# A change to a kernel

A Trainium2 kernel in Tile. Each change is traced through the code before it is run; then its result is given, and at the end why.

## The reference

~~~python
import jax, jax.numpy as jnp
from jax import lax
import numpy as np
D_MODEL = 2048
BATCH = 1
SEQ = 512
DEPTH = 1
D_HGRN = D_MODEL // 2
HGRN_HEAD_DIM = 128
HGRN_HEADS = D_HGRN // HGRN_HEAD_DIM
D_CONV = D_MODEL - D_HGRN
D_MIX = D_HGRN + D_CONV
CONV_WIDTH = 3
CHUNK = 64
D_FF = -(-8 * D_MODEL // (3 * 256)) * 256
EPS = 1e-6
SPLIT_SIZES = (D_HGRN, D_HGRN, D_HGRN, D_HGRN, D_HGRN, D_CONV, D_CONV, D_CONV)
D_IN_PROJ = sum(SPLIT_SIZES)
SPLIT_OFFSETS = [int(o) for o in np.cumsum(SPLIT_SIZES)[:-1]]
kernel_name = "bidir_hgrn2_shortconv_hybrid"
def _rmsnorm(x, w):
    x32 = x.astype(jnp.float32)
    y = x32 * lax.rsqrt(jnp.mean(x32 * x32, axis=-1, keepdims=True) + EPS)
    return (y * w.astype(jnp.float32)).astype(x.dtype)
def _lower_bounds(lb_param):
    c = jnp.cumsum(jax.nn.softmax(lb_param.astype(jnp.float32), axis=0), axis=0)
    return c - c[0:1]
def _chunk_recurrence(q, k, v, log_f):
    bsz, s, h, dk = q.shape
    dv = v.shape[-1]
    n = s // CHUNK
    def to_chunks(t):
        return t.reshape(bsz, n, CHUNK, h, t.shape[-1]).transpose(1, 0, 3, 2, 4)
    mask = jnp.tril(jnp.ones((CHUNK, CHUNK), dtype=bool))[:, :, None]
    def step(state, inp):
        qi, ki, vi, gi = inp
        b = jnp.cumsum(gi, axis=-2)
        o_inter = jnp.einsum('bhck,bhkv->bhcv', qi * jnp.exp(b), state)
        diff = b[..., :, None, :] - b[..., None, :, :]
        decay = jnp.exp(jnp.where(mask, diff, -jnp.inf))
        scores = jnp.einsum('bhtk,bhsk,bhtsk->bhts', qi, ki, decay)
        o_intra = jnp.einsum('bhts,bhsv->bhtv', scores, vi)
        b_last = b[..., -1:, :]
        new_state = state * jnp.exp(b_last)[..., 0, :, None] + jnp.einsum(
            'bhck,bhcv->bhkv', ki * jnp.exp(b_last - b), vi)
        return new_state, o_inter + o_intra
    state0 = jnp.zeros((bsz, h, dk, dv), jnp.float32)
    _, o = lax.scan(step, state0, (to_chunks(q), to_chunks(k), to_chunks(v), to_chunks(log_f)))
    return o.transpose(1, 0, 3, 2, 4).reshape(bsz, s, h, dv)
def _hgrn2_mixer(q_pre, fz_fwd, fz_bwd, i_pre, gate, lb_f, lb_b, norm_w):
    bsz, s, _ = q_pre.shape
    def heads(t):
        return t.reshape(bsz, s, HGRN_HEADS, HGRN_HEAD_DIM).astype(jnp.float32)
    q = jax.nn.silu(heads(q_pre))
    v = heads(i_pre)
    def gates(fz, lb):
        lb = lb.reshape(HGRN_HEADS, HGRN_HEAD_DIM)
        log_f = jnp.logaddexp(jnp.log(lb), jnp.log1p(-lb) + jax.nn.log_sigmoid(heads(fz)))
        return -jnp.expm1(log_f), log_f
    k_f, g_f = gates(fz_fwd, lb_f)
    k_b, g_b = gates(fz_bwd, lb_b)
    o_fwd = _chunk_recurrence(q, k_f, v, g_f)
    flip = lambda t: jnp.flip(t, axis=1)
    o_bwd = flip(_chunk_recurrence(flip(q), flip(k_b), flip(v), flip(g_b)))
    o = _rmsnorm(o_fwd + o_bwd, norm_w.reshape(HGRN_HEADS, HGRN_HEAD_DIM))
    o = o.reshape(bsz, s, D_HGRN) * jax.nn.silu(gate.astype(jnp.float32))
    return o.astype(q_pre.dtype)
def _short_conv_mixer(b_gate, c_gate, h, conv_w):
    u = c_gate * h
    rhs = conv_w[:, None, :].astype(u.dtype)
    y = lax.conv_general_dilated(u, rhs, window_strides=(1,), padding=((1, 1),),
                                 dimension_numbers=('NWC', 'WIO', 'NWC'),
                                 feature_group_count=D_CONV)
    return b_gate * y
def setup_inputs(seed: int = 0) -> dict:
    key = jax.random.key(seed)
    ks = jax.random.split(key, 12)
    f32 = jnp.float32
    nrm = lambda k, shape, fan_in: jax.random.normal(k, shape, f32) * (fan_in ** -0.5)
    return {
        "x": jax.random.normal(ks[0], (BATCH, SEQ, D_MODEL), f32),
        "attn_norm_w": 1.0 + 0.02 * jax.random.normal(ks[1], (DEPTH, D_MODEL), f32),
        "w_in": nrm(ks[2], (DEPTH, D_MODEL, D_IN_PROJ), D_MODEL),
        "lb_fwd": 0.1 * jax.random.normal(ks[3], (DEPTH, D_HGRN), f32),
        "lb_bwd": 0.1 * jax.random.normal(ks[4], (DEPTH, D_HGRN), f32),
        "hgrn_norm_w": 1.0 + 0.02 * jax.random.normal(ks[5], (DEPTH, D_HGRN), f32),
        "conv_w": nrm(ks[6], (DEPTH, CONV_WIDTH, D_CONV), CONV_WIDTH),
        "w_out": nrm(ks[7], (DEPTH, D_MIX, D_MODEL), D_MIX),
        "ffn_norm_w": 1.0 + 0.02 * jax.random.normal(ks[8], (DEPTH, D_MODEL), f32),
        "w_gate_up": nrm(ks[9], (DEPTH, D_MODEL, 2 * D_FF), D_MODEL),
        "w_down": nrm(ks[10], (DEPTH, D_FF, D_MODEL), D_FF),
        "final_norm_w": 1.0 + 0.02 * jax.random.normal(ks[11], (D_MODEL,), f32),
    }
def reference(x, attn_norm_w, w_in, lb_fwd, lb_bwd, hgrn_norm_w, conv_w, w_out,
              ffn_norm_w, w_gate_up, w_down, final_norm_w):
    lbs_f = _lower_bounds(lb_fwd)
    lbs_b = _lower_bounds(lb_bwd)
    for l in range(DEPTH):
        h = _rmsnorm(x, attn_norm_w[l])
        proj = jnp.einsum('bsd,de->bse', h, w_in[l])
        q_pre, fz_f, fz_b, i_pre, gate, b_gate, c_gate, h_conv = jnp.split(proj, SPLIT_OFFSETS, axis=-1)
        y_rec = _hgrn2_mixer(q_pre, fz_f, fz_b, i_pre, gate, lbs_f[l], lbs_b[l], hgrn_norm_w[l])
        y_conv = _short_conv_mixer(b_gate, c_gate, h_conv, conv_w[l])
        mixed = jnp.concatenate([y_rec, y_conv], axis=-1)
        x = x + jnp.einsum('bse,ed->bsd', mixed, w_out[l])
        h2 = _rmsnorm(x, ffn_norm_w[l])
        g, u = jnp.split(jnp.einsum('bsd,df->bsf', h2, w_gate_up[l]), 2, axis=-1)
        x = x + jnp.einsum('bsf,fd->bsd', jax.nn.silu(g) * u, w_down[l])
    return _rmsnorm(x, final_norm_w)
_drawn_inputs = setup_inputs
def setup_inputs(seed=0):
    import zlib
    import numpy as np
    out = dict(_drawn_inputs(seed))
    spreads = {}
    factors = {'hgrn_norm_w': 7.588, 'ffn_norm_w': 4.744, 'final_norm_w': 2.903}
    for name, (base, spread) in spreads.items():
        noise = np.random.default_rng([zlib.crc32(name.encode()), seed]).standard_normal(out[name].shape)
        drawn = base * np.exp(spread * noise) if base else spread * noise
        out[name] = __import__('jax').numpy.asarray(drawn.astype(out[name].dtype))
    for name, factor in factors.items():
        out[name] = (out[name] * factor).astype(out[name].dtype)
    return out
~~~

## The kernel

This version passes the check below.

~~~python
import math
from contextlib import ExitStack
import concourse.bass as bass
import concourse.tile as tile
from concourse import mybir
F32 = mybir.dt.float32
F32R = mybir.dt.float32r
I32 = mybir.dt.int32
AF = mybir.ActivationFunctionType
ALU = mybir.AluOpType
PSUM = bass.MemoryType.PSUM
DRAM = bass.MemoryType.DRAM
P = 128
T = 512
DM = 2048
KT = DM // P
NH = 8
NCV = 8
DFF = 5632
FT = DFF // P
EPS = 1e-6
KBLOCKS = [16, 16, 12]
H = T // 2
QW = 8 * P
PRE = 10
RAWB, HLB = 4, 5
SPN, TPN, HPN = 39, 8, 18
C_ATT, C_LBF, C_LBB, C_HN, C_CV, C_FFN, C_FIN = 0, 16, 24, 32, 40, 64, 80
NSM = 96
def vap(t, off, dims):
    a = t[:]
    return bass.AP(a.tensor, a.offset + off, [list(a.ap[0])] + [list(d) for d in dims])
class K:
    def __init__(self, ctx, tc):
        self.tc, self.nc, self.ctx = tc, tc.nc, ctx
        self.n = 0
        self.const = self.pool(ctx, "const", 1)
        self.wp = self.pool(ctx, "wp", 3)
        self.dp = self.pool(ctx, "dp", 1, DRAM)
    def pool(self, ctx, name, bufs, space=None, **kw):
        if space is not None:
            kw["space"] = space
        return ctx.enter_context(self.tc.tile_pool(name=name, bufs=bufs, **kw))
    def nm(self, s):
        self.n += 1
        return f"{s}_{self.n}"
    def slot(self, dt=F32, pool=None):
        return (pool or self.tp).tile([P, T], dt, tag="s", name=self.nm("s"))
    def bank(self, tag):
        return self.ps.tile([P, T], F32, tag=tag, name=self.nm(tag), bufs=self.banks[tag])
    def constants(self, small):
        nc = self.nc
        c = self.const
        self.mhalf = c.tile([P, 4], F32, name="mhalf")
        nc.vector.memset(self.mhalf, -0.5)
        warm = c.tile([P, 4], F32, name="warm")
        nc.scalar.activation(warm, self.mhalf, AF.Sigmoid)
        self.sm = c.tile([P, NSM], F32, name="sm")
        nc.scalar.dma_start(out=self.sm, in_=small)
        self.ones = c.tile([P, P], F32, name="ones")
        nc.gpsimd.memset(self.ones, 1.0)
        self.ident = c.tile([P, P], F32, name="ident")
        self.block_diag(self.ident, 1)
    def block_diag(self, e, B):
        nc = self.nc
        n = P // B
        nc.gpsimd.affine_select(e, self.ones, [[-B, n], [0, B]], ALU.is_ge, 0.0, 0, 1)
        nc.gpsimd.affine_select(e, e, [[B, n], [0, B]], ALU.is_ge, 0.0, B - 1, -1)
    def rec_constants(self, pool):
        nc = self.nc
        self.masks = []
        prev = self.ident
        for lb in range(7):
            if lb < 6:
                e = pool.tile([P, P], F32, tag="eq", name=f"eq{lb}", bufs=2)
                self.block_diag(e, 2 << lb)
            else:
                e = self.ones
            m = pool.tile([P, P], I32, name=f"mask{lb}")
            nc.vector.tensor_tensor(out=m, in0=e, in1=prev, op=ALU.subtract)
            self.masks.append(m)
            prev = e
        d = pool.tile([P, 16], F32, name="lb_d")
        lb = self.sm[:, C_LBF:C_LBF + 16]
        nc.vector.tensor_tensor(out=d, in0=lb, in1=lb, op=ALU.subtract)
        base = pool.tile([P, 16], F32, name="lb_base")
        nc.vector.memset(base, math.e)
        ex = pool.tile([P, 16], F32, name="lb_e")
        nc.gpsimd.tensor_tensor(out=ex, in0=base, in1=d, op=ALU.pow)
        rs = pool.tile([P, 16], F32, name="lb_r")
        nc.vector.reciprocal(out=rs, in_=ex)
        nc.vector.tensor_tensor(out=ex, in0=ex, in1=rs, op=ALU.mult)
        self.lb = pool.tile([P, 16], F32, name="lb")
        nc.vector.tensor_tensor(out=self.lb, in0=ex, in1=ex, op=ALU.subtract)
        self.omlb = pool.tile([P, 16], F32, name="omlb")
        nc.vector.tensor_scalar(out=self.omlb, in0=self.lb, scalar1=-1.0, scalar2=1.0,
                                op0=ALU.mult, op1=ALU.add)
    def sub(self, out, a, b):
        self.nc.vector.tensor_tensor(out=out, in0=a, in1=b, op=ALU.subtract)
    def add(self, out, a, b):
        self.nc.vector.tensor_tensor(out=out, in0=a, in1=b, op=ALU.add)
    def mul(self, out, a, b):
        self.nc.vector.tensor_tensor(out=out, in0=a, in1=b, op=ALU.mult)
    def split(self, hi, lo, src):
        self.nc.scalar.copy(hi, src)
        self.sub(lo, src, hi.bitcast(F32))
    def split_scaled(self, hi, lo, src, w):
        self.nc.scalar.activation(hi, src, AF.Copy, scale=w)
        self.nc.vector.scalar_tensor_tensor(out=lo, in0=src, scalar=w, in1=hi.bitcast(F32),
                                            op0=ALU.mult, op1=ALU.subtract)
    def hl(self, src, w=None, pool=None):
        pool = pool or self.sp
        hi, lo = self.slot(F32R, pool), self.slot(F32R, pool)
        if w is None:
            self.split(hi, lo, src)
        else:
            self.split_scaled(hi, lo, src, w)
        return hi, lo
    def load(self, dram, n=DM, pieces=1):
        raw = self.wp.tile([P, DM], F32, tag="raw", name=self.nm("raw"), bufs=RAWB)
        c = n // pieces
        for i in range(pieces):
            s = slice(i * c, (i + 1) * c)
            self.nc.sync.dma_start(out=raw[:, s], in_=dram[:, s])
        return raw
    def wsplit(self, src, n=QW, pieces=1):
        hi = self.wp.tile([P, QW], F32R, tag="hi", name=self.nm("hi"), bufs=HLB)
        lo = self.wp.tile([P, QW], F32R, tag="lo", name=self.nm("lo"), bufs=HLB)
        c = n // pieces
        for i in range(pieces):
            s = slice(i * c, (i + 1) * c)
            self.split(hi[:, s], lo[:, s], src[:, s])
        return hi, lo
    def weights(self, dram, n=DM, pieces=1):
        raw = self.load(dram, n, pieces)
        p = max(1, pieces * QW // n)
        return [self.wsplit(raw[:, c:min(c + QW, n)], min(QW, n - c), p) for c in range(0, n, QW)]
    def mm3(self, out, ahi, alo, bhi, blo, start, stop, **kw):
        mm = self.nc.tensor.matmul
        mm(out, ahi, bhi, start=start, stop=False, **kw)
        mm(out, ahi, blo, start=False, stop=False, **kw)
        mm(out, alo, bhi, start=False, stop=stop, **kw)
    def gemm(self, ws, act, t0=0, tn=T, tick=None):
        ps = self.bank("g")
        n = len(act)
        for k in range(n):
            hi, lo = ws[k // 8]
            s = slice((k % 8) * P, (k % 8 + 1) * P)
            ah, al = act[k]
            self.mm3(ps[:, :tn], hi[:, s], lo[:, s], ah[:, t0:t0 + tn], al[:, t0:t0 + tn],
                     k == 0, k == n - 1)
            if tick and k in (3, 7, 11, 15):
                tick()
        return ps
    def rstd(self, sq, n, tn=T):
        for r in self.rstd_steps(sq, n, tn):
            pass
        return r
    def rstd_steps(self, sq, n, tn=T):
        nc = self.nc
        g = tn // P
        ps = self.bank("m")
        for i in range(g):
            nc.tensor.matmul(ps[:, i:i + 1], sq[:, i * P:(i + 1) * P], self.ones[:, 0:1],
                             start=True, stop=True)
        ms = self.const.tile([P, 4], F32, tag="rs_ms", name=self.nm("ms"), bufs=2)
        nc.vector.tensor_scalar(out=ms[:, :g], in0=ps[:, :g], scalar1=1.0 / n, scalar2=EPS,
                                op0=ALU.mult, op1=ALU.add)
        rc = self.const.tile([P, 4], F32, tag="rs_rc", name=self.nm("rc"), bufs=2)
        nc.gpsimd.tensor_tensor(out=rc[:, :g], in0=ms[:, :g], in1=self.mhalf[:, :g], op=ALU.pow)
        diag = self.slot()
        nc.vector.tensor_tensor(
            out=vap(diag, 0, [[P, g], [1, P]]), in0=vap(self.ident, 0, [[0, g], [1, P]]),
            in1=vap(rc, 0, [[1, g], [0, P]]), op=ALU.mult)
        yield
        pb = self.bank("m")
        nc.tensor.matmul(pb[:, :tn], self.ones, diag[:, :tn], start=True, stop=True)
        yield rc, pb
    def stationary(self, Kt, B):
        kc = self.slot()
        self.nc.scalar.copy(vap(kc, 0, [[2 * B, T // (2 * B)], [B, 2], [1, B]]),
                            vap(Kt, 0, [[2 * B, T // (2 * B)], [T + B, 2], [1, B]]))
        return kc
    def recurrence(self, q, Kt, T1, V, res):
        nc = self.nc
        rp = self.rp
        Qt = rp.tile([P, 2, T], F32, tag="Q", name=self.nm("Q"))
        self.mul(Qt[:, 0, :], q, T1[:, 1, :])
        self.mul(Qt[:, 1, :], q, T1[:, 0, :])
        A = rp.tile([P, 4, T], F32, tag="A", name=self.nm("A"))
        kd = self.slot()
        self.add(kd, Kt[:, 0, :], Kt[:, 1, :])
        self.mul(kd, kd, q)
        kc = self.stationary(Kt, 1)
        yield
        yield
        dc = self.bank("m")
        for g in range(4):
            nc.tensor.matmul(dc[:, g:g + 1], kd[:, g * P:(g + 1) * P], self.ones[:, 0:1],
                             start=True, stop=True)
        Ad = vap(A, 0, [[T + P, 4], [1, P]])
        self.mul(Ad, vap(self.ident, 0, [[0, 4], [1, P]]), vap(dc, 0, [[1, 4], [0, P]]))
        Tl, n = T1, T
        for lb in range(9):
            B = 1 << lb
            if B < P:
                ps = self.bank("r")
                for g in range(4):
                    dims = [[2 * B, P // (2 * B)], [T + B, 2], [1, B]]
                    nc.tensor.matmul(ps[:, g * P:(g + 1) * P], kc[:, g * P:(g + 1) * P],
                                     vap(Qt, g * P, dims), start=True, stop=True)
            elif B == P:
                ps = self.bank("r")
                for g in range(4):
                    d = g % 2
                    t = g ^ 1
                    nc.tensor.matmul(ps[:, g * P:(g + 1) * P], Kt[:, d, g * P:(g + 1) * P],
                                     Qt[:, 1 - d, t * P:(t + 1) * P], start=True, stop=True)
            else:
                for d in range(2):
                    ps = self.bank("r")
                    tq = 256 * (1 - d)
                    for j in range(2):
                        s = 2 * d + j
                        nc.tensor.matmul(ps[:, j * 256:(j + 1) * 256],
                                         Kt[:, d, s * P:(s + 1) * P],
                                         Qt[:, 1 - d, tq:tq + 256], start=True, stop=True)
                    nc.scalar.copy(A[:, 2 * d:2 * d + 2, tq:tq + 256],
                                   vap(ps, 0, [[256, 2], [1, 256]]))
                break
            np_ = T // (2 * B)
            kap = vap(Kt, 0, [[T + B, 2], [2 * B, np_], [1, B]])
            self.mul(kap, kap, vap(Tl, 1, [[n - 1, 2], [2, np_], [0, B]]))
            if 2 * B < P:
                kc = self.stationary(Kt, 2 * B)
            qb = vap(Qt, 0, [[2 * B, np_], [1, B]])
            self.mul(qb, qb, vap(Tl, n + 1, [[2, np_], [0, B]]))
            qf = vap(Qt, T + B, [[2 * B, np_], [1, B]])
            self.mul(qf, qf, vap(Tl, 0, [[2, np_], [0, B]]))
            if B < P:
                Tn = rp.tile([P, 2, n // 2], F32, tag=f"T{n // 2}", name=self.nm("T"))
                self.mul(Tn, vap(Tl, 0, [[n, 2], [2, n // 2]]), vap(Tl, 1, [[n, 2], [2, n // 2]]))
                Tl, n = Tn, n // 2
                nc.vector.copy_predicated(Ad, vap(self.masks[lb], 0, [[0, 4], [1, P]]),
                                          vap(ps, 0, [[P, 4], [1, P]]))
            else:
                nc.scalar.copy(vap(A, P, [[1280, 2], [384, 2], [1, P]]),
                               vap(ps, 0, [[256, 2], [128, 2], [1, P]]))
            yield
        yield "free"
        po = self.bank("r")
        for s in range(4):
            nc.tensor.matmul(po, V[s], A[:, s, :], start=(s == 0), stop=(s == 3))
        res.append(po)
def body(tc, xT, small, wi, wp, wo, wg, wd, out):
    with ExitStack() as ctx:
        k = K(ctx, tc)
        k.constants(small)
        k.sp = k.pool(ctx, "sp", SPN)
        k.tp = k.pool(ctx, "tp", TPN)
        k.ps = k.pool(ctx, "ps", 1, PSUM)
        k.banks = {"g": 4, "r": 3, "m": 1}
        x1d = k.dp.tile([KT, P, T], F32, name="x1d")
        pre = k.dp.tile([PRE, P, T], F32, name="pre")
        xnd = k.dp.tile([KT, P, H], F32, name="xnd")
        md = k.dp.tile([KT, P, T], F32, name="md")
        hd = k.dp.tile([FT, P, T], F32, name="hd")
        with tc.manual_schedule(engines={mybir.EngineType.PE}):
            mhl = mixer(k, ctx, xT, wi, wp, md)
        xn, forms = out_proj(k, xT, mhl, wo, x1d, xnd, pre, wg)
        with tc.manual_schedule(engines={mybir.EngineType.PE}):
            gate_up(k, forms, pre, wg, hd)
        down(k, hd, x1d, wd, out)
def mixer(k, ctx, xT, wi, wp, md):
    nc = k.nc
    rctx = ExitStack()
    k.rp = k.pool(rctx, "rp", 1)
    k.rec_constants(k.rp)
    sm = k.sm
    col = lambda i: sm[:, i:i + 1]
    hT = []
    raw = [k.wp.tile([P, DM], F32, tag="raw", name=k.nm("raw"), bufs=RAWB) for _ in range(2)]
    w0 = []
    for kt in range(KT):
        xs = k.slot()
        nc.sync.dma_start(out=xs, in_=xT[kt])
        if kt % 2 == 0:
            j = kt // 2
            s = slice((j % 4) * T, (j % 4 + 1) * T)
            nc.sync.dma_start(out=raw[j // 4][:, s], in_=wi[0, j // 4, :, s])
        hT.append(k.hl(xs, col(C_ATT + kt)))
        if kt % 2 == 0:
            if kt % 4 == 0:
                w0.append([k.wp.tile([P, QW], F32R, tag=t, name=k.nm(t), bufs=HLB) for t in ("hi", "lo")])
            d = slice((j % 2) * T, (j % 2 + 1) * T)
            k.split(w0[-1][0][:, d], w0[-1][1][:, d], raw[j // 4][:, s])
    pending = []
    free = []
    def tick():
        if pending:
            got = next(pending[0], "end")
            if got == "end":
                pending.pop(0)
            free.append(got)
    def values_mm(w, first):
        if first:
            pss = [k.bank(t) for t in "rrrg"]
            order = [(kt, t) for kt in range(KT) for t in range(4)]
        else:
            two = [k.bank("g") for _ in range(2)]
            pss = [two[t // 2] for t in range(4)]
            order = [(kt, t) for t in range(4) for kt in range(KT)]
        outs = [pss[t][:, o:o + 256] for t in range(4) for o in [0 if first else (t % 2) * 256]]
        for i, (kt, t) in enumerate(order):
            hi, lo = w[kt // 4]
            e = slice((kt % 4) * 256, (kt % 4 + 1) * 256)
            s = slice(t * P, (t + 1) * P)
            k.mm3(outs[t], hT[kt][0][:, s], hT[kt][1][:, s], hi[:, e], lo[:, e],
                  kt == 0, kt == KT - 1)
            if i % 8 == 7:
                tick()
        return outs
    def values(pss):
        vs = []
        for t in range(4):
            v = k.rp.tile([P, 256], F32, tag="v", name=k.nm("v"), bufs=8)
            nc.scalar.activation(v, pss[t], AF.Copy, scale=rk[:, t:t + 1])
            vs.append(v)
        return vs
    def proj_mm(i):
        return k.gemm(k.weights(wp[i]), hT, tick=tick)
    def evac(ps, pool=None):
        z = k.slot(pool=pool)
        k.mul(z, ps, R)
        return z
    def proj(i, pool=None):
        return evac(proj_mm(i), pool)
    psv = values_mm(w0, True)
    ps0 = [proj_mm(0)]
    ssum = k.slot(pool=k.sp)
    for kt in range(KT):
        xs = k.slot()
        nc.sync.dma_start(out=xs, in_=xT[kt])
        if kt == 0:
            nc.scalar.activation(ssum, xs, AF.Square)
        else:
            nc.scalar.activation(xs, xs, AF.Square)
            k.add(ssum, ssum, xs)
    ps0.append(proj_mm(1))
    rcol, rps = k.rstd(ssum, DM)
    R = k.slot(pool=k.sp)
    nc.scalar.copy(R, rps)
    rk = k.rp.tile([P, 4], F32, name="rk")
    nc.vector.tensor_copy(out=rk, in_=rcol)
    V = values(psv)
    mixed = {}
    mhl = []
    def again(i):
        if i in mixed:
            m = mixed[i]
        else:
            m = k.slot()
            nc.sync.dma_start(out=m, in_=md[i])
        return k.hl(m, pool=k.hp if i < 9 else None)
    def keep(i, m):
        if i >= KT - 2:
            mixed[i] = m
        else:
            nc.sync.dma_start(out=md[i], in_=m)
    def head_rest(h, q, Kt, T1, vs, get_gt):
        res = []
        yield from k.recurrence(q, Kt, T1, vs, res)
        o = k.slot()
        nc.scalar.copy(o, res[0])
        sq = k.slot()
        nc.scalar.activation(sq, o, AF.Square)
        yield
        for r in k.rstd_steps(sq, P):
            if r is None:
                yield
        k.mul(o, o, r[1])
        nc.vector.scalar_tensor_tensor(out=o, in0=o, scalar=col(C_HN + h), in1=get_gt[0],
                                       op0=ALU.mult, op1=ALU.mult)
        keep(h, o)
    for h in range(NH):
        hh = (h % 2) * P
        vs = [v[:, hh:hh + P] for v in V]
        q = evac(ps0[0], k.sp) if h == 0 else proj(4 * h, k.sp)
        s = k.slot()
        nc.scalar.activation(s, q, AF.Sigmoid)
        k.mul(q, q, s)
        z0 = evac(ps0[1]) if h == 0 else proj(4 * h + 1)
        if h:
            while "free" not in free:
                tick()
        free.clear()
        Kt = k.rp.tile([P, 2, T], F32, tag="K", name=k.nm("K"))
        T1 = k.rp.tile([P, 2, T], F32, tag="T512", name=k.nm("T1"))
        for d in range(2):
            z = z0 if d == 0 else proj(4 * h + 2)
            c = d * 8 + h
            nc.scalar.activation(T1[:, d, :], z, AF.Sigmoid)
            nc.scalar.activation(Kt[:, d, :], z, AF.Sigmoid, scale=-1.0)
            nc.vector.tensor_scalar(out=T1[:, d, :], in0=T1[:, d, :],
                                    scalar1=k.omlb[:, c:c + 1], scalar2=k.lb[:, c:c + 1],
                                    op0=ALU.mult, op1=ALU.add)
            nc.vector.tensor_scalar_mul(out=Kt[:, d, :], in0=Kt[:, d, :],
                                        scalar1=k.omlb[:, c:c + 1])
        gt = []
        pending.append(head_rest(h, q, Kt, T1, vs, gt))
        if len(pending) == 1:
            tick()
        g = proj(4 * h + 3, k.sp)
        s = k.slot()
        nc.scalar.activation(s, g, AF.Sigmoid)
        k.mul(g, g, s)
        gt.append(g)
        if h % 2 == 1 and h < NH - 1:
            w = [x for j in range(2) for x in k.weights(wi[(h + 1) // 2, j])]
            V = values(values_mm(w, False))
    for j in range(NCV):
        b = proj(32 + 3 * j)
        cg = proj(32 + 3 * j + 1)
        hc = proj(32 + 3 * j + 2)
        u = k.const.tile([P, T + 2], F32, tag="u", name=k.nm("u"), bufs=1)
        nc.vector.memset(u[:, 0:1], 0.0)
        nc.vector.memset(u[:, T + 1:T + 2], 0.0)
        k.mul(u[:, 1:T + 1], cg, hc)
        w = [col(C_CV + 3 * j + i) for i in range(3)]
        y = k.slot(pool=k.sp if 8 + j >= KT - 2 else None)
        nc.vector.tensor_scalar_mul(out=y, in0=u[:, 0:T], scalar1=w[0])
        for i in (1, 2):
            nc.vector.scalar_tensor_tensor(out=y, in0=u[:, i:T + i], scalar=w[i], in1=y,
                                           op0=ALU.mult, op1=ALU.add)
        k.mul(y, y, b)
        keep(8 + j, y)
        if j == 1:
            while pending:
                tick()
            rctx.close()
            k.hp = k.pool(ctx, "hp", HPN, reuse_waits="tile")
        if j >= 1:
            while len(mhl) < min(9, 2 * j):
                mhl.append(again(len(mhl)))
    while len(mhl) < KT:
        mhl.append(again(len(mhl)))
    return mhl
def norm_rows(k, ssum):
    _, pb = k.rstd(ssum, DM, H)
    R = k.slot()
    k.nc.scalar.copy(R[:, :H], pb[:, :H])
    return R[:, :H]
def out_proj(k, xT, mhl, wo, x1d, xnd, pre, wg):
    nc = k.nc
    xn = []
    F = {}
    def form(name, j, src, pool=None):
        f = k.slot(F32R, pool or k.sp)
        k.split(f[:, :H], f[:, H:], src)
        F[name, j] = (f[:, :H], f[:, H:])
    def scale(h, kt):
        x = xn[h][kt]
        nc.vector.scalar_tensor_tensor(out=x, in0=x, scalar=k.sm[:, C_FFN + kt:C_FFN + kt + 1],
                                       in1=R, op0=ALU.mult, op1=ALU.mult)
        return x
    def first(f):
        t = first_products(k, F, wg, f)
        nc.sync.dma_start(out=pre[f], in_=t)
    order = [j + 8 * i for j in range(8) for i in range(2)]
    for h in range(2):
        ts = slice(h * H, (h + 1) * H)
        pairs = [k.slot(pool=k.sp) for _ in range(8)]
        xn.append([pairs[kt % 8][:, (kt // 8) * H:(kt // 8 + 1) * H] for kt in range(KT)])
        sums = ssum if h else None
        ssum = k.slot()[:, :H]
        for e in range(KT):
            ws = k.weights(wo[e])
            xs = k.slot()[:, :H]
            nc.sync.dma_start(out=xs, in_=xT[e, :, ts])
            ps = k.gemm(ws, mhl, h * H, H)
            x1 = xn[h][e]
            k.add(x1, ps[:, :H], xs)
            nc.sync.dma_start(out=x1d[e, :, ts], in_=x1)
            if e == 0:
                nc.scalar.activation(ssum, x1, AF.Square)
            else:
                sq = k.slot()[:, :H]
                nc.scalar.activation(sq, x1, AF.Square)
                k.add(ssum, ssum, sq)
            if h and e == 0:
                steps = k.rstd_steps(sums, DM, H)
                next(steps)
            if h and e == 1:
                _, pb = next(steps)
                R = k.slot()[:, :H]
                nc.scalar.copy(R, pb[:, :H])
            if h and 2 <= e < 10:
                for kt in order[2 * e - 4:2 * e - 2]:
                    x = scale(0, kt)
                    nc.sync.dma_start(out=xnd[kt], in_=x)
                    form(("b11", "b21")[kt // 8], kt % 8, x)
    for f in range(3):
        first(f)
    steps = k.rstd_steps(ssum, DM, H)
    next(steps)
    _, pb = next(steps)
    R = k.slot()[:, :H]
    nc.scalar.copy(R, pb[:, :H])
    for j in range(8):
        if 3 + j < PRE:
            first(3 + j)
        tmp = k.slot()
        t1, t2 = tmp[:, :H], tmp[:, H:]
        old = k.slot()
        b12, b22 = scale(1, j), scale(1, 8 + j)
        b11, b21 = old[:, :H], old[:, H:]
        nc.sync.dma_start(out=b11, in_=xnd[j])
        nc.sync.dma_start(out=b21, in_=xnd[8 + j])
        pl = k.hp if j < 3 else None
        p3 = k.hp if j < 4 else None
        k.sub(t1, b12, b11)
        form("t1", j, t1, p3)
        k.sub(t2, b22, t1)
        form("t2", j, t2, p3)
        form("b22", j, b22, p3)
        k.sub(b12, b22, b12)
        form("t3", j, b12, pl)
        k.sub(b21, b21, t2)
        form("t4", j, b21, pl)
    return xn, F
def product(k, ps, w, F, name, start, stop):
    for j in range(8):
        s = slice(j * P, (j + 1) * P)
        bh, bl = F[name, j]
        k.mm3(ps[:, :H], w[0][:, s], w[1][:, s], bh, bl, start and j == 0, stop and j == 7,
              skip_group_check=True)
def first_products(k, F, wg, f):
    raw = k.load(wg[f])
    keep = k.slot()
    a = k.bank("r")
    for i, name in enumerate(("b11", "b21")):
        product(k, a, k.wsplit(raw[:, i * QW:(i + 1) * QW]), F, name, i == 0, i == 1)
        k.nc.scalar.copy(keep[:, i * H:(i + 1) * H], a[:, :H])
    return keep
def gate_up(k, F, pre, wg, hd):
    nc = k.nc
    for f in range(FT):
        r1 = k.load(wg[f])
        r2 = k.load(wg[FT + f])
        a11, a12, a21, a22 = r1[:, :QW], r1[:, QW:], r2[:, :QW], r2[:, QW:]
        g = k.slot()
        v = k.slot()
        c5, c22 = v[:, :H], v[:, H:]
        b, d = k.bank("g"), k.bank("g")
        early = f < PRE
        if early:
            c1 = k.slot()[:, :H]
            nc.sync.dma_start(out=c1, in_=pre[f, :, :H])
            nc.sync.dma_start(out=g[:, :H], in_=pre[f, :, H:])
        else:
            w = k.wsplit(a11)
            product(k, b, w, F, "b11", True, False)
            nc.scalar.copy(g[:, :H], b[:, :H])
        S = a21
        k.add(S, a21, a22)
        w = k.wsplit(S)
        product(k, d, w, F, "t1", True, False)
        nc.scalar.copy(c5, d[:, :H])
        k.sub(S, S, a11)
        w = k.wsplit(S)
        product(k, b, w, F, "t2", early, False)
        if early:
            k.add(g[:, H:], c1, b[:, :H])
        else:
            nc.scalar.copy(g[:, H:], b[:, :H])
            a = k.bank("r")
            w = k.wsplit(a12)
            product(k, a, w, F, "b21", True, True)
            k.add(g[:, :H], g[:, :H], a[:, :H])
        k.sub(a12, a12, S)
        k.sub(S, a22, S)
        w = k.wsplit(S)
        product(k, b, w, F, "t3", False, False)
        if early:
            k.add(c22, c1, b[:, :H])
        else:
            nc.scalar.copy(c22, b[:, :H])
        w = k.wsplit(a12)
        product(k, d, w, F, "b22", False, True)
        k.add(g[:, H:], g[:, H:], d[:, :H])
        w = k.wsplit(a22)
        product(k, b, w, F, "t4", False, True)
        s = k.slot()
        nc.scalar.activation(s, g, AF.Sigmoid)
        k.mul(g, g, s)
        k.add(v[:, H:], c22, c5)
        k.mul(g[:, H:], g[:, H:], v[:, H:])
        if early:
            k.add(c5, c1, b[:, :H])
            k.mul(g[:, :H], g[:, :H], c5)
        else:
            k.mul(g[:, :H], g[:, :H], b[:, :H])
        nc.sync.dma_start(out=hd[f], in_=g)
def down(k, hd, x1d, wd, out):
    nc = k.nc
    acc = []
    f0 = 0
    for nb in KBLOCKS:
        hid = []
        for i in range(nb):
            t = k.slot()
            nc.sync.dma_start(out=t, in_=hd[f0 + i])
            hid.append(k.hl(t, pool=k.hp if i < 9 else None))
        w = [wd[d, :, f0 * P:(f0 + nb) * P] for d in range(KT)]
        if f0 + nb == FT:
            for h in range(2):
                last(k, w, nb, hid, acc, out, h)
        else:
            for d in range(KT):
                if f0 == 0:
                    t = k.slot(pool=k.sp)
                    nc.sync.dma_start(out=t, in_=x1d[d])
                    acc.append(t)
                ps = k.gemm(k.weights(w[d], nb * P), hid)
                k.add(acc[d], acc[d], ps)
        f0 += nb
def last(k, w, nb, hid, acc, out, h):
    nc = k.nc
    ts = slice(h * H, (h + 1) * H)
    ssum = k.slot()[:, :H]
    for d in range(KT):
        ps = k.gemm(k.weights(w[d], nb * P), hid, h * H, H)
        a = acc[d][:, ts]
        k.add(a, a, ps[:, :H])
        if d == 0:
            nc.scalar.activation(ssum, a, AF.Square)
        else:
            sq = k.slot()[:, :H]
            nc.scalar.activation(sq, a, AF.Square)
            k.add(ssum, ssum, sq)
        nc.scalar.activation(a, a, AF.Copy, scale=k.sm[:, C_FIN + d:C_FIN + d + 1])
    _, pb = k.rstd(ssum, DM, H)
    for d in range(KT):
        a = acc[d][:, ts]
        k.mul(a, a, pb[:, :H])
        (nc.sync if d % 2 else nc.scalar).dma_start(out=out[d, :, ts], in_=a)
def layout(x, attn_norm_w, w_in, lb_fwd, lb_bwd, hgrn_norm_w, conv_w, w_out, ffn_norm_w,
           w_gate_up, w_down, final_norm_w):
    import numpy as np
    c = np.ascontiguousarray
    cols = lambda v: np.asarray(v).reshape(-1, P).T
    x, w_in, w_out = np.asarray(x), np.asarray(w_in)[0], np.asarray(w_out)[0]
    wgu, wdn = np.asarray(w_gate_up)[0], np.asarray(w_down)[0]
    conv = np.asarray(conv_w)[0].reshape(3, 8, P).transpose(2, 1, 0).reshape(P, 24)
    small = np.concatenate([cols(attn_norm_w), cols(lb_fwd), cols(lb_bwd), cols(hgrn_norm_w), conv,
                            cols(ffn_norm_w), cols(final_norm_w)], axis=1)
    win = w_in.reshape(KT, P, 64, P)
    order = []
    for h in range(NH):
        order += [h, 8 + h, 16 + h, 32 + h]
    for j in range(NCV):
        order += [40 + j, 48 + j, 56 + j]
    wp = win[:, :, order, :].transpose(2, 1, 0, 3).reshape(56, P, DM)
    wi = w_in[:, 3072:4096].reshape(2, 8, P, 4, 256).transpose(3, 0, 2, 1, 4).reshape(4, 2, P, DM)
    return {
        "xT": c(x[0].T).reshape(KT, P, T),
        "small": c(small),
        "wi": c(wi),
        "wp": c(wp),
        "wo": c(w_out.reshape(KT, P, KT, P).transpose(2, 1, 0, 3).reshape(KT, P, DM)),
        "wg": c(wgu.reshape(KT, P, 2 * FT, P).transpose(2, 1, 0, 3).reshape(2 * FT, P, DM)),
        "wd": c(wdn.reshape(FT, P, KT, P).transpose(2, 1, 0, 3).reshape(KT, P, DFF)),
    }
def kernel(**inputs):
    import numpy as np
    import concourse.bacc as _bacc
    from concourse.bass_utils import run_bass_kernel_spmd as _run
    arrays = layout(**inputs)
    nc = _bacc.Bacc("TRN2", target_bir_lowering=False, num_devices=1)
    args = [nc.dram_tensor(n, a.shape, mybir.dt.from_np(a.dtype), kind="ExternalInput").ap()
            for n, a in arrays.items()]
    args.append(nc.dram_tensor("outT", (KT, P, T), F32, kind="ExternalOutput").ap())
    with tile.TileContext(nc) as tc:
        body(tc, *args)
    r = _run(nc, [arrays], core_ids=[0])
    got = r.results[0]["outT"]
    return np.ascontiguousarray(got.reshape(DM, T).T).reshape(1, T, DM)
~~~

## The check

Each version is built for the chip and then run in the instruction-level simulator with its race detector on. The run must end, and the outputs must be finite and agree with the reference within bounds. A version can fail by a data race, a semaphore race, a deadlock, NaN or inf, wrong values, a read of memory that it has not written, or a refusal by the build. The simulator fills memory that was never written with NaN and refuses most reads of bytes that still belong to an earlier tile. Tile gives a tile its slot at its first write; tiles of one tag take their slots in the order in which the code first writes them, while other ready work may be reordered; a deadlock over slots is found when the kernel is built.

## Change 1, to the kernel above

~~~diff
--- before.py
+++ after.py
@@ -268,7 +268,8 @@
         with tc.manual_schedule(engines={mybir.EngineType.PE}):
             mhl = mixer(k, ctx, xT, wi, wp, md)
         xn, forms = out_proj(k, xT, mhl, wo, x1d, xnd, pre, wg)
-        with tc.manual_schedule(engines={mybir.EngineType.PE}):
+        E = mybir.EngineType
+        with tc.manual_schedule(engines={E.PE, E.DVE, E.Activation}):
             gate_up(k, forms, pre, wg, hd)
         down(k, hd, x1d, wd, out)
 def mixer(k, ctx, xT, wi, wp, md):
@@ -542,65 +543,113 @@
         product(k, a, k.wsplit(raw[:, i * QW:(i + 1) * QW]), F, name, i == 0, i == 1)
         k.nc.scalar.copy(keep[:, i * H:(i + 1) * H], a[:, :H])
     return keep
+class Pair:
+    def __init__(self, k, f, wg, pre, hd):
+        self.k, self.f, self.pre, self.hd = k, f, pre, hd
+        self.early = f < PRE
+        r1, r2 = k.load(wg[f]), k.load(wg[FT + f])
+        self.a11, self.a12, self.a21, self.a22 = r1[:, :QW], r1[:, QW:], r2[:, :QW], r2[:, QW:]
+        self.S = self.a21
+    def tiles(self):
+        k = self.k
+        self.g, self.v = k.slot(), k.slot()
+        self.c5, self.c22 = self.v[:, :H], self.v[:, H:]
+        self.b, self.d = k.bank("g"), k.bank("g")
+        if self.early:
+            self.c1 = k.slot()[:, :H]
+            k.nc.sync.dma_start(out=self.c1, in_=self.pre[self.f, :, :H])
+            k.nc.sync.dma_start(out=self.g[:, :H], in_=self.pre[self.f, :, H:])
+    def sop(self, p):
+        k = self.k
+        if p == 5:
+            k.add(self.S, self.a21, self.a22)
+        elif p == 6:
+            k.sub(self.S, self.S, self.a11)
+        elif p == 3:
+            k.sub(self.a12, self.a12, self.S)
+        elif p == 7:
+            k.sub(self.S, self.a22, self.S)
+    def src(self, p):
+        return {1: self.a11, 2: self.a12, 3: self.a12, 4: self.a22}.get(p, self.S)
+    def product(self, p, w, F):
+        k = self.k
+        if p == (5 if self.early else 1):
+            self.tiles()
+        if p == 2:
+            self.a = k.bank("r")
+        bank, name, start, stop = {
+            1: ("b", "b11", True, False), 2: ("a", "b21", True, True), 3: ("d", "b22", False, True),
+            4: ("b", "t4", False, True), 5: ("d", "t1", True, False),
+            6: ("b", "t2", self.early, False), 7: ("b", "t3", False, False)}[p]
+        product(k, getattr(self, bank), w, F, name, start, stop)
+    def gather(self, out):
+        k = self.k
+        if self.early:
+            k.add(out, self.c1, self.b[:, :H])
+        else:
+            k.nc.scalar.copy(out, self.b[:, :H])
+    def post(self, p):
+        k, g = self.k, self.g
+        lo, hi = g[:, :H], g[:, H:]
+        if p == 1:
+            self.gather(lo)
+        elif p == 5:
+            k.nc.scalar.copy(self.c5, self.d[:, :H])
+        elif p == 6:
+            self.gather(hi)
+        elif p == 2:
+            k.add(lo, lo, self.a[:, :H])
+        elif p == 3:
+            k.add(hi, hi, self.d[:, :H])
+            self.s = k.slot()
+            k.nc.scalar.activation(self.s, g, AF.Sigmoid)
+        elif p == 7:
+            self.gather(self.c22)
+            k.mul(g, g, self.s)
+            k.add(self.c22, self.c22, self.c5)
+            k.mul(hi, hi, self.c22)
+        elif p == 4:
+            if self.early:
+                self.gather(self.c5)
+                k.mul(lo, lo, self.c5)
+            else:
+                k.mul(lo, lo, self.b[:, :H])
+            k.nc.sync.dma_start(out=self.hd[self.f], in_=g)
 def gate_up(k, F, pre, wg, hd):
-    nc = k.nc
-    for f in range(FT):
-        r1 = k.load(wg[f])
-        r2 = k.load(wg[FT + f])
-        a11, a12, a21, a22 = r1[:, :QW], r1[:, QW:], r2[:, :QW], r2[:, QW:]
-        g = k.slot()
-        v = k.slot()
-        c5, c22 = v[:, :H], v[:, H:]
-        b, d = k.bank("g"), k.bank("g")
-        early = f < PRE
-        if early:
-            c1 = k.slot()[:, :H]
-            nc.sync.dma_start(out=c1, in_=pre[f, :, :H])
-            nc.sync.dma_start(out=g[:, :H], in_=pre[f, :, H:])
-        else:
-            w = k.wsplit(a11)
-            product(k, b, w, F, "b11", True, False)
-            nc.scalar.copy(g[:, :H], b[:, :H])
-        S = a21
-        k.add(S, a21, a22)
-        w = k.wsplit(S)
-        product(k, d, w, F, "t1", True, False)
-        nc.scalar.copy(c5, d[:, :H])
-        k.sub(S, S, a11)
-        w = k.wsplit(S)
-        product(k, b, w, F, "t2", early, False)
-        if early:
-            k.add(g[:, H:], c1, b[:, :H])
-        else:
-            nc.scalar.copy(g[:, H:], b[:, :H])
-            a = k.bank("r")
-            w = k.wsplit(a12)
-            product(k, a, w, F, "b21", True, True)
-            k.add(g[:, :H], g[:, :H], a[:, :H])
-        k.sub(a12, a12, S)
-        k.sub(S, a22, S)
-        w = k.wsplit(S)
-        product(k, b, w, F, "t3", False, False)
-        if early:
-            k.add(c22, c1, b[:, :H])
-        else:
-            nc.scalar.copy(c22, b[:, :H])
-        w = k.wsplit(a12)
-        product(k, d, w, F, "b22", False, True)
-        k.add(g[:, H:], g[:, H:], d[:, :H])
-        w = k.wsplit(a22)
-        product(k, b, w, F, "t4", False, True)
-        s = k.slot()
-        nc.scalar.activation(s, g, AF.Sigmoid)
-        k.mul(g, g, s)
-        k.add(v[:, H:], c22, c5)
-        k.mul(g[:, H:], g[:, H:], v[:, H:])
-        if early:
-            k.add(c5, c1, b[:, :H])
-            k.mul(g[:, :H], g[:, :H], c5)
-        else:
-            k.mul(g[:, :H], g[:, :H], b[:, :H])
-        nc.sync.dma_start(out=hd[f], in_=g)
+    L = HLB - 1
+    steps = []
+    for f in range(FT + 1):
+        for p in (1, 5, 4, 2, 6, 3, 7):
+            g = f - (p == 4)
+            if 0 <= g < FT and not (g < PRE and p < 3):
+                steps.append((g, p))
+    pairs = {}
+    ws = {}
+    def pair(f):
+        if f < FT and f not in pairs:
+            pairs[f] = Pair(k, f, wg, pre, hd)
+        return pairs.get(f)
+    def sop(i):
+        if i < len(steps):
+            f, p = steps[i]
+            pair(f).sop(p)
+            if p == 6:
+                pair(f + 1)
+    def wsplit(i):
+        if i < len(steps):
+            f, p = steps[i]
+            ws[i] = k.wsplit(pair(f).src(p))
+    sop(0)
+    for i in range(L):
+        wsplit(i)
+        sop(i + 1)
+    for i, (f, p) in enumerate(steps):
+        if i:
+            pairs[steps[i - 1][0]].post(steps[i - 1][1])
+        sop(i + L + 1)
+        wsplit(i + L)
+        pairs[f].product(p, ws.pop(i), F)
+    pairs[steps[-1][0]].post(steps[-1][1])
 def down(k, hd, x1d, wd, out):
     nc = k.nc
     acc = []
~~~

### Trace

1. Hunks, in order.
 - `body`: the manual region around `gate_up` widens from PE to `{E.PE, E.DVE, E.Activation}`.
 - New class `Pair`: same raw halves, tp slots `g`, `v`, `c1`, `s`, banks `b`, `d` (tag "g", 4), `a` (tag "r", 3).
 - `gate_up`: a step list, with product 4 of pair g moved behind product 5 of pair g+1. Splits run `L = HLB - 1 = 4` steps ahead and the in-place sums five ahead. Tags raw (4) and hi/lo (5) are touched.

2. Step list by hand. f=0: (0,5),(0,6),(0,3),(0,7), since 4 would give g=-1. f=1: (1,5),(0,4),(1,6),(1,3),(1,7). f=10: (10,1),(10,5),(9,4),(10,2),(10,6),(10,3),(10,7). f=44 gives only (43,4). Early pairs have 5 products and the others 7, as before.

3. Algebra. The old code put t2, t3, t4 (after b11 if late) into `b`, and t1, b22 into `d`. New order 6, 7, 4 for `b` and 5, 3 for `d`: the same sums. Start flags: late p1 starts `b`, early p6 starts `b` (`self.early`), p5 starts `d`, p2 starts `a`. Each is the first product on its own bank, which fits the Trainium skill's PSUM rule that the first matmul of a group clears the written bits of its whole bank. `b`, `d` and `a` are separate one-bank tiles, so no group clears another's.

4. Partial reads of a bank. `post` of step i-1 is written before the product of step i. c5 is copied from `d` after 5 and before 3. hi is taken from `b` after 6 and before 7. c22 is taken after 7 and before 4; for f=43, (43,7) and (43,4) are adjacent, and `pairs[steps[i - 1][0]].post(...)` still precedes the product. Tile tracks these read-then-write pairs.

5. The elementwise chain. Sigmoid at post 3 needs both halves of g: early lo comes from the DMA of `pre`; late lo comes from post 1 plus post 2, both before 3. hi is post 6 plus `d` at post 3. Post 7 forms g*s, c22+c5, hi*c22. Post 4 reuses c5 only after that sum, then scales lo. All bytes have a writer before their reader, and the store to `hd` follows both halves.

6. Do the in-place sums overtake a split? Prologue: sop0, w0, sop1, w1, sop2, w2, sop3, w3, sop4. Main i=0 gives sop5 and then w4; i=1 gives sop6 and then w5. So in the main loop sop(s+1) precedes wsplit(s), the reverse of the prologue. That would spoil data if step s+1 rewrote what step s splits.
 Neighbours there, leaving out 4(f-1) then 2(f) and 7 then 4 at f=43, where sop does nothing:
 - 5 then 4: sop 4 does nothing.
 - 4(f-1) then 6(f): different pairs.
 - 2 then 6: a12 against S.
 - 6 then 3: S is split while a12 is rewritten.
 - 3 then 7: a12 is split while S is rewritten.
 - 7 then the next pair: different tiles.
 - 1 then 5: a11 against a21.
 The one dangerous neighbour, 5 then 6, occurs only at f=0, steps 0 and 1, where the prologue runs `wsplit(i)` before `sop(i + 1)`.

7. Two apart: sop(s+2) follows wsplit(s). So w5 precedes sop6 when a 4 lies between; w6 precedes sop7, which rewrites S; w2 precedes sop3 because 6 lies between. sop3 reads S after sop6 and before sop7. Every split sees the intended value.

8. Raw slots. `pair(f + 1)` is loaded inside sop of (f,6). Four slots hold pairs f-1 and f, so the load waits for the release of f-1. For early f, the last reader, the split for (f-1,4), is written just after that load. Is this a cycle? f=1: sop6 loads pair 2, then w5 splits a22 of pair 0. w5 is on ACT and DVE and needs hi/lo slot of step 0, whose product was issued at i=0. Nothing between needs pair 2; SP is outside the manual set. The c1 and g loads that DVE needs up to there were written earlier. No cycle. For late f the split of (f-1,4) is already written.

9. hi/lo slots. At trip i, steps i..i+4 are live, five in all; w(i+4) takes the slot of step i-1, whose product was already on the PE stream. The ACT and DVE streams first hold post(i-1), which waits for the same product. That ordering is consistent on all three in-order streams.

10. tp slots, 8. At the overlap of product 5(f+1) with 4(f): c1, g, v of f and c1, g, v of f+1 make six; s(f) dies at post 7(f), before. s(f+1) starts at post 3(f+1), after post 4(f). At most seven, plus a store draining, which needs no later instruction. First-write order c1, g, v, s per pair stays consistent with program order.

11. Banks "g": b and d of two pairs, four. A new `d(f+1)` needs a bank of f-1, freed by post 4(f-1), written earlier. At f=10, `b` is first written at p1(10), while b(9) waits for its p4; d(9) was freed at post 3(9). It fits.

12. Could the `pairs` dictionary hold slots? Release depends on accessors, not on Python references: in the mixer `w0` stays referenced with four hi and four lo tiles while five-slot tags rotate.

13. Borders. The out_proj tail has earlier first writes on tags s, raw, hi, lo, and does not depend on gate_up; `down` comes after on those tags and on `hd`. Manual order over DVE and ACT therefore adds no back edge. Operands keep their kinds: one PSUM input per VectorE op, ScalarE reading PSUM, no GpSimd. How the builder treats three manual engines is not printed; `DVE` and `Activation` are ordinary engine names. The method's inner `product(...)` resolves to the module function.

14. Weighing: no fault was found. The riskiest new access is sop running one step ahead of the split; it is closed by the tuple `(1, 5, 4, 2, 6, 3, 7)`, which keeps 4 between 5 and 6, and by the prologue order for pair 0. Next is the raw load written before its slot's last reader. The remaining risk is a slot deadlock at the region's borders. The forecast is a pass.

Verdict before the run: it passes the check (chance of passing: 85 in 100).

### Result

The version passed the check.

## Why change 1 passed

A near version gave wrong values:

~~~text
output 0 (1, 512, 2048): relative error 1.521e-01 (under 2e-2 is asked for); farthest at (0, 506, 989): 2.3365390300750732 for -1.369178295135498
~~~

From that version to this one:

~~~diff
--- before.py
+++ after.py
@@ -642,6 +642,6 @@
     sop(0)
     for i in range(L):
+        wsplit(i)
         sop(i + 1)
-        wsplit(i)
     for i, (f, p) in enumerate(steps):
         if i:
~~~

Several weight forms share one buffer: `self.S = self.a21` holds a21+a22 for product 5, and `k.sub(self.S, self.S, self.a11)` then overwrites it for product 6. Tile keeps dependent accesses to one tile in the order in which they are written, so a wrong order on the page gives wrong numbers, not a race.

In the main loop `sop(i + L + 1)` stands before `wsplit(i + L)`, so the sum of step s+1 precedes the split of step s. In this step order that would harm only 5 followed directly by 6. The tuple `(1, 5, 4, 2, 6, 3, 7)` puts product 4 of the previous pair between them for every f from 1 to 43. Pair 0 has no previous pair: its steps begin (0,5), (0,6), (0,3), (0,7), and its (0,4) comes only after (1,5). Its step 0 is covered by the prologue, where `wsplit(i)` comes before `sop(i + 1)`.

The near version swapped those two lines. There sop(1) turned S into a21+a22-a11 before step 0 split it, so product 5 used wrong weights. The other prologue trips stay harmless: each sum rewrites a different tile from the one its step splits. Bank `d` feeds only c5 and `g[:, H:]`, tokens 256 to 511. The message reports finite values, error 1.521e-01, farthest at token 506, which fits.

The trace in hindsight. The forecast was right. Step 6 decided it: it found that "The one dangerous neighbour, 5 then 6, occurs only at f=0" and that the prologue order covers it. The near version's run fails just as that step implies.



Steps 8 to 11, on raw, hi/lo, tp and bank slots, and step 13, which rested on the unprinted treatment of three manual engines, are settled for the build and the simulator by the pass: no slot deadlock was found and the region was accepted. A run on a chip is not run.

To carry over. When a software pipeline splits weights that are summed in place, list for each step which later in-place sum overwrites its source, and check prologue and main loop separately, especially the first pair, where an interleaved step is missing.
